# A change to a kernel

A Trainium2 kernel in Tile. Each change is traced through the code before it is run; then its result is given, and at the end why.

## The inputs

From the reference program:

~~~python
D_MODEL = 1024
BATCH = 1
SEQ = 512
DEPTH = 2
N_MIXERS = 2
N_HEADS = 16
HEAD_DIM = D_MODEL // N_HEADS
Q_BLOCK = 128
CONV_WIDTH = 3
D_FF = 4 * D_MODEL
PLE_DIM = 256
N_ATTN = (DEPTH + 1) // 2
N_CONV = DEPTH // 2
RMS_EPS = 1e-6
NEG_INF = -1e30
kernel_name = "fox_shortconv_hybrid_trunk"
_drawn_inputs = setup_inputs
def setup_inputs(seed: int = 0) -> dict:
    key = jax.random.key(seed)
    ks = jax.random.split(key, 14)
    f32 = jnp.float32
    nrm = lambda k, shape, scale: jax.random.normal(k, shape, f32) * scale
    x = jax.random.normal(ks[0], (BATCH, SEQ, D_MODEL), f32)
    p = jax.random.normal(ks[1], (DEPTH, BATCH, SEQ, PLE_DIM), f32)
    norm_g = 1.0 + nrm(ks[2], (DEPTH, 6, D_MODEL), 0.05)
    w_attn_in = nrm(ks[3], (N_ATTN, D_MODEL, 3 * D_MODEL + N_HEADS), D_MODEL ** -0.5)
    b_forget = 2.0 + nrm(ks[4], (N_ATTN, N_HEADS), 0.5)
    w_attn_out = nrm(ks[5], (N_ATTN, D_MODEL, D_MODEL), D_MODEL ** -0.5)
    w_conv_in = nrm(ks[6], (N_CONV, D_MODEL, 3 * D_MODEL), D_MODEL ** -0.5)
    conv_w = nrm(ks[7], (N_CONV, CONV_WIDTH, D_MODEL), CONV_WIDTH ** -0.5)
    w_conv_out = nrm(ks[8], (N_CONV, D_MODEL, D_MODEL), D_MODEL ** -0.5)
    w_mlp_up = nrm(ks[9], (DEPTH, D_MODEL, D_FF), D_MODEL ** -0.5)
    w_mlp_down = nrm(ks[10], (DEPTH, D_FF, D_MODEL), D_FF ** -0.5)
    w_ple_proj = nrm(ks[11], (DEPTH, PLE_DIM, D_MODEL), PLE_DIM ** -0.5)
    w_ple_gate = nrm(ks[12], (DEPTH, D_MODEL, D_MODEL), D_MODEL ** -0.5)
    return {"x": x, "p": p, "norm_g": norm_g, "w_attn_in": w_attn_in,
            "b_forget": b_forget, "w_attn_out": w_attn_out, "w_conv_in": w_conv_in,
            "conv_w": conv_w, "w_conv_out": w_conv_out, "w_mlp_up": w_mlp_up,
            "w_mlp_down": w_mlp_down, "w_ple_proj": w_ple_proj, "w_ple_gate": w_ple_gate}
def setup_inputs(seed=0):
    import zlib
    import numpy as np
    out = dict(_drawn_inputs(seed))
    spreads = {}
    factors = {}
    for name, (base, spread) in spreads.items():
        noise = np.random.default_rng([zlib.crc32(name.encode()), seed]).standard_normal(out[name].shape)
        drawn = base * np.exp(spread * noise) if base else spread * noise
        out[name] = __import__('jax').numpy.asarray(drawn.astype(out[name].dtype))
    for name, factor in factors.items():
        out[name] = (out[name] * factor).astype(out[name].dtype)
    return out
~~~

## The kernel

This version passes the check below.

~~~python
from contextlib import ExitStack
import concourse.bass as bass
import concourse.tile as tile
from concourse import mybir
from concourse._compat import with_exitstack
from concourse.masks import make_identity
F32 = mybir.dt.float32
F32R = mybir.dt.float32r
AF = mybir.ActivationFunctionType
ALU = mybir.AluOpType
PSUM = bass.MemoryType.PSUM
DRAM = bass.MemoryType.DRAM
P = 128
D = 1024
S = 512
H = 16
HD = 64
FF = 4096
KT = D // P
NB = S // P
EPS = 1e-6
NEG = -1e30
PUT_OFF = 46000
LAG = 2
AHEAD = 2
PAGES = 60
SUMS = 5
RAWS = 14
LEAD = 1
V_CHUNKS = ((768, 272), (0, 512), (512, 256))
SOON = 8
O_SOON = 1
FEW = 4
BLOCKS = ((0, 0), (1, 0), (0, 1), (1, 1), (2, 1), (3, 1), (2, 0), (3, 0))
EARLY = 4
TURNED = 2
BY_HAND = 2
LEFT = 10
LATE = 0
PRODUCTS = {
    1: ("A11", "B11"), 2: ("A12", "B21"), 3: ("S4", "B22"), 4: ("A22", "T4"),
    5: ("S1", "T1"), 6: ("S2", "T2"), 7: ("S3", "T3"),
}
STEPS = (1, 2, 4, 5, 6, 7, 3)
SEVENS = "cb"
QUARTERS = ("A11", "A12", "S2", "S1", "S3", "S4", "A22")
ON_POOL = ('S3', 'S4')
class Pair:
    def __init__(self, hi, lo):
        self.hi, self.lo = hi, lo
    def at(self, view):
        return Pair(view(self.hi), view(self.lo))
@with_exitstack
def trunk(ctx: ExitStack, tc, x, pT, g, wv, wqk, bf, wo, wci, wcq, cw, wco, wup, wdn, wpp, wpg, out):
    nc = tc.nc
    pool = lambda name, bufs, **k: ctx.enter_context(tc.tile_pool(name=name, bufs=bufs, **k))
    consts = pool("consts", 1)
    raws = pool("raws", RAWS)
    normed = pool("normed", 1)
    pages = pool("pages", PAGES)
    small = pool("small", 8)
    psum = pool("psum", 8, space=PSUM)
    dram = pool("dram", 1, space=DRAM)
    sums = pool("sums", SUMS)
    def page(name, dtype=F32):
        return pages.tile([P, S], dtype, tag="pg", name=name)
    def bank(name):
        return psum.tile([P, S], F32, tag="ps", name=name)
    def stat(name, n=1, dtype=F32):
        return small.tile([P, n], dtype, tag=f"st{n}", name=name, bufs=32 if n == 1 else 8)
    ident = consts.tile([P, P], F32, tag="ident", name="ident")
    make_identity(nc, ident)
    junk = consts.tile([P, S], F32, tag="junk", name="junk")
    neg_half = consts.tile([P, 1], F32, tag="neg_half", name="neg_half")
    nc.gpsimd.memset(neg_half, -0.5)
    loads, order, where, ready, fetched, begun = [], [], {}, {}, [], [0]
    derived, recipes = {}, {}
    last_norm = []
    def plan(key, src):
        where[key] = len(order)
        order.append((key, len(loads)))
        loads.append(src)
    def plan_sums(key, forms, quarters, sums):
        at = {}
        for name, src in quarters:
            at[name] = len(loads)
            loads.append(src)
        for name in forms:
            where[(*key, *name)] = len(order)
            order.append(((*key, *name), at.get(name, key)))
        recipes[key] = at, sums
    def plan_down(l, gr):
        key = "dn", l, gr
        at = {}
        for name, r, c in (("B11", 0, 0), ("B21", 1, 0), ("B22", 1, 1)):
            for p in range(2):
                at[name, p] = len(loads)
                loads.append(wdn[l, c, 4 * gr + 2 * p + r])
        for i in STEPS:
            for p in range(2):
                name = PRODUCTS[i][1]
                where[(*key, name, p)] = len(order)
                order.append(((*key, name, p), at.get((name, p), key)))
        recipes[key] = l, gr
    def add_up(l, gr):
        block = lambda r, c: wdn[l, c, 4 * gr + r : 4 * gr + r + 3 : 2].rearrange("k p c -> p k c")
        B11, B21, B12, B22 = (block(r, c) for c in range(2) for r in range(2))
        T = {}
        for name, first, second in (("T1", B11, B12), ("T3", B12, B22),
                                    ("T2", B22, "T1"), ("T4", B21, "T2")):
            T[name] = t = sums.tile([P, 2, S], F32, tag="sum", name=f"{name}_{l}_{gr}")
            nc.sync.dma_start(t, first)
            second = T[second] if isinstance(second, str) else second
            nc.gpsimd.dma_start(t, second, accum_op=ALU.add)
        for name, t in T.items():
            for p in range(2):
                derived["dn", l, gr, name, p] = t[:, p, :]
    def plan_sevens(key, srcs):
        plan_sums(
            key,
            [(f,) for f in QUARTERS],
            [((name,), src) for name, src in zip(("A11", "A12", "A21", "A22"), srcs)],
            [
                ((name,), (a,), (b,), op)
                for name, a, b, op in (
                    ("S1", "A21", "A22", ALU.add), ("S2", "S1", "A11", ALU.subtract),
                    ("S3", "A11", "A21", ALU.subtract), ("S4", "A12", "S2", ALU.subtract),
                )
            ],
        )
    def fetch(upto):
        while len(fetched) < min(upto, len(loads)):
            n = len(fetched)
            raw = raws.tile([P, S], F32, tag="raw", name=f"raw{n}")
            fetched.append(raw)
            src = loads[n]
            nc.sync.dma_start(raw[:, : src.shape[-1]], src)
    def derive(key):
        if key[0] == "dn":
            add_up(*recipes.pop(key))
            return
        at, sums = recipes.pop(key)
        fetch(max(at.values()) + 1)
        B = {name: fetched[n][:, :S] for name, n in at.items()}
        for name, a, b, op in sums:
            t = page("_".join(str(u) for u in (*key, *name)))
            derived[(*key, *name)] = t
            B[name] = t[:, :S]
            ins = nc.gpsimd.tensor_tensor(out=B[name], in0=B[a], in1=B[b], op=op)
            if last_norm:
                tc.add_manual_dep(
                    ins.ins, last_norm.pop().ins.name,
                    mybir.DependencyInfo(mybir.DependencyClass.Sync, mybir.DependencyReason.DATA),
                )
    def prepare(upto):
        while begun[0] < min(upto, len(order)):
            n = begun[0]
            begun[0] += 1
            key, at = order[n]
            for of in (key[:3], key[:2]):
                if of in recipes:
                    derive(of)
            hi, lo = page(f"wh{n}", F32R), page(f"wl{n}", F32R)
            if isinstance(at, tuple):
                raw, w = derived.pop(key), S
                eng = nc.gpsimd if key[0] == "dn" or key[-1] in ON_POOL else nc.vector
            else:
                fetch(at + 1)
                raw, eng, w = fetched[at], nc.vector, loads[at].shape[-1]
                fetched[at] = None
            split(hi[:, :w], lo[:, :w], raw[:, :w], eng)
            ready[key] = Pair(hi[:, :w], lo[:, :w])
    def wide(*key, soon=SOON):
        prepare(where[key] + 1 + soon)
        return ready[key]
    def narrow(*key, k, c, soon=SOON):
        c += k % 2 * 256
        return wide(*key, k // 2, soon=soon).at(lambda u: u[:, c : c + P])
    for l in range(2):
        if l == 0:
            for c, (_, width) in enumerate(V_CHUNKS):
                for k in range(KT * width // 512 if width < 272 else KT):
                    plan(("v", c, k), wv[c][k])
            for i in range(KT):
                for j in range(4):
                    plan(("qk", i, j), wqk[i, j])
            for k in range(KT):
                for n in range(2):
                    plan(("o", n, k), wo[n, k])
        else:
            for s, key in enumerate((("cu", 0), ("b", 0), ("cu", 1))):
                for j in range(4):
                    plan((*key, j), wci[s, j])
            for i in range(2, KT, 2):
                for name in "ucb":
                    s = "cub".index(name)
                    if name in SEVENS:
                        plan_sevens((name, i), [wcq[i // 2 - 1, s, j] for j in range(4)])
                    else:
                        for j in range(4):
                            plan((name, i, j), wcq[i // 2 - 1, s, j])
            for n in range(2):
                for k in range(KT):
                    plan(("co", n, k), wco[n, k])
        for gr in range(8):
            for i in range(2):
                for j in range(4):
                    plan(("up", l, 2 * gr + i, j), wup[l, 2 * gr + i, j])
            if gr < 7:
                plan_down(l, gr)
                continue
            for n in range(2):
                for f in range(4):
                    plan(("dn", l, gr, n, f), wdn[l, n, 4 * gr + f])
        for k in range(2):
            plan(("p", l, k), pT[l, :, k, :])
        for n in range(2):
            for k in range(2):
                plan(("pp", l, n, k), wpp[l, n, k])
        for n in range(2):
            for k in range(KT):
                plan(("pg", l, n, k), wpg[l, n, k])
    streamed, later = [0], []
    def put_off(key, work, columns=PUT_OFF):
        later.append((streamed[0] + columns, key, work))
    def due():
        while later and later[0][0] <= streamed[0]:
            later.pop(0)[2]()
    def need(*keys):
        while any(k in keys for _, k, _ in later):
            later.pop(0)[2]()
    def mm3(ps, a, b, start, stop):
        nc.tensor.matmul(ps, a.hi, b.hi, start=start, stop=False)
        nc.tensor.matmul(ps, a.lo, b.hi, start=False, stop=False)
        nc.tensor.matmul(ps, a.hi, b.lo, start=False, stop=stop)
        streamed[0] += 3 * ps.shape[-1]
        due()
    def split(hi, lo, src, eng=nc.vector):
        nc.scalar.copy(hi, src)
        eng.tensor_tensor(out=lo, in0=src, in1=hi.bitcast(F32), op=ALU.subtract)
    def gain(l, i):
        ts = [page(f"g{l}_{i}_{n}") for n in range(2)]
        for n in range(2):
            nc.sync.dma_start(
                ts[n][:, :S],
                g[6 * l + i : 6 * l + i + 1, n * S : (n + 1) * S].partition_broadcast(P),
            )
        return ts
    def rstd(parts, name):
        v, y = stat(f"{name}_v"), stat(f"{name}_y")
        nc.gpsimd.tensor_scalar(
            out=v, in0=parts[0], scalar1=parts[1], scalar2=EPS, op0=ALU.add, op1=ALU.add
        )
        nc.gpsimd.tensor_tensor(out=y, in0=v, in1=neg_half, op=ALU.pow)
        return y
    def squares(src, name):
        ss = stat(name)
        nc.scalar.activation(junk, src, AF.Square, scale=D**-0.5, accum_out=ss)
        return ss
    def stats(t, xs, name):
        return rstd([squares(xs[n][:, :S], f"{name}_q{n}_{t}") for n in range(2)], f"{name}_r{t}")
    def scaled(t, n, xs, r, gB, name):
        h = page(f"{name}_h{t}_{n}")
        last_norm[:] = [nc.vector.scalar_tensor_tensor(
            out=h[:, :S], in0=xs[n][:, :S], scalar=r, in1=gB[n][:, :S],
            op0=ALU.mult, op1=ALU.mult,
        )]
        return h
    def turned(t, n, h, name):
        ps = bank(f"{name}_p{t}_{n}")
        for j in range(4):
            nc.tensor.transpose(ps[:, j * P : (j + 1) * P], h[:, j * P : (j + 1) * P], ident)
        return ps
    def keep(t, n, ps, hT):
        to = lambda h: h[:, 4 * n : 4 * n + 4, t * P : (t + 1) * P]
        split(to(hT.hi), to(hT.lo), ps.rearrange("p (j c) -> p j c", j=4))
    def pre_norm(t, xs, gB, hT, name, also=lambda t, n, ps: None):
        r = stats(t, xs, name)
        hs = [scaled(t, n, xs, r, gB, name) for n in range(2)]
        def turn():
            for n in range(2):
                ps = turned(t, n, hs[n], name)
                keep(t, n, ps, hT)
                also(t, n, ps)
        put_off(t, turn)
    turned_x = Pair(
        *(normed.tile([P, KT, S], F32R, tag=f"hT{s}", name=f"hT{s}") for s in "hl")
    )
    def gained(m, gB, n, name, out=None):
        mg = page(name) if out is None else out
        nc.vector.tensor_tensor(out=mg[:, :S], in0=m, in1=gB[n][:, :S], op=ALU.mult)
        return mg
    def residual(t, mg, sums, xs, name):
        r = rstd(sums, f"{name}_r{t}")
        for n in range(2):
            nc.vector.scalar_tensor_tensor(
                out=xs[n][:, :S], in0=mg[n][:, :S], scalar=r, in1=xs[n][:, :S],
                op0=ALU.mult, op1=ALU.add,
            )
    def load_x(name, t):
        xs = [page(f"{name}{t}_{n}") for n in range(2)]
        for n in range(2):
            eng = nc.scalar if name == "xa" and n else nc.sync
            eng.dma_start(xs[n][:, :S], x[t * P : (t + 1) * P, n * S : (n + 1) * S])
        return xs
    def tokens_of(pair, t):
        return pair.at(lambda h: h[:, t * P : (t + 1) * P])
    def tokens(pair, k, t):
        return pair.at(lambda h: h[:, k, t * P : (t + 1) * P])
    def soon(t, n):
        return FEW if n else SOON
    def mixer_out(kind, lhs, xs, gB, then, opened):
        mgs, sums = {}, {}
        for t, n in BLOCKS:
            if (t, n) == (2, 0):
                prepare(where[kind, 1, KT - 1] + 1 + SOON)
            at = (t, n) in opened
            ps = opened.pop((t, n)) if at else bank(f"{kind}{n}_{t}")
            for k in range(KT - 1 if at else 0, KT):
                mm3(ps, lhs(k, t), wide(kind, n, k, soon=soon(t, n)), k == 0, k == KT - 1)
            sums[t, n] = squares(ps, f"{kind}s{n}_{t}")
            mgs[t, n] = gained(ps, gB, n, f"{kind}m{n}_{t}")
            if (t, 1 - n) in mgs:
                residual(t, *([d.pop((t, i)) for i in range(2)] for d in (mgs, sums)), xs[t],
                         f"{kind}r")
                then(t)
    def attention(hT, first_x, g0, by_hand):
        b_f = consts.tile([P, H], F32, tag="bf", name="b_f")
        vs = [[page(f"v{t}_{i}", F32R) for i in range(4)] for t in range(NB)]
        n_f = NB * H
        logit = stat("logit", n_f)
        lf = Pair(stat("lf_h", n_f, F32R), stat("lf_l", n_f, F32R))
        neg_c = dram.tile([NB, H, S], F32, tag="neg_c", name="neg_c")
        def logs():
            e, u, lg = stat("f_e", n_f), stat("f_u", n_f), stat("f_l", n_f)
            neg = stat("f_n", n_f)
            nc.vector.tensor_scalar(out=neg, in0=logit, scalar1=-1.0, scalar2=None, op0=ALU.mult)
            nc.vector.tensor_tensor(out=neg, in0=logit, in1=neg, op=ALU.min)
            nc.scalar.activation(e, neg, AF.Exp)
            nc.vector.tensor_scalar(out=u, in0=e, scalar1=1.0, scalar2=None, op0=ALU.add)
            nc.scalar.activation(lg, u, AF.Ln)
            rest, ru = stat("f_r", n_f), stat("f_ru", n_f)
            nc.vector.scalar_tensor_tensor(
                out=rest, in0=u, scalar=-1.0, in1=e, op0=ALU.add, op1=ALU.subtract
            )
            nc.vector.reciprocal(ru, u)
            nc.vector.tensor_tensor(out=rest, in0=rest, in1=ru, op=ALU.mult)
            nc.vector.tensor_tensor(out=lg, in0=lg, in1=rest, op=ALU.subtract)
            logf = stat("logf", n_f)
            nc.vector.scalar_tensor_tensor(
                out=logf, in0=logit, scalar=0.0, in1=lg, op0=ALU.min, op1=ALU.subtract
            )
            split(lf.hi, lf.lo, logf)
        def sums_of_logs(tri):
            ps_c = bank("ps_c")
            for b in range(NB):
                for half in (lf.hi, lf.lo):
                    nc.tensor.matmul(
                        ps_c[:H, b * P :], half[:, b * H : (b + 1) * H], tri[:, : S - b * P],
                        start=b == 0 and half is lf.hi, stop=b == NB - 1 and half is lf.lo,
                    )
            c_T = page("c_T")
            nc.vector.tensor_copy(c_T[:H, :S], ps_c[:H, :])
            for b in range(NB):
                n = (b + 1) * P
                t = page(f"neg_c{b}")
                nc.vector.tensor_scalar(
                    out=t[:H, :n], in0=c_T[:H, :n], scalar1=c_T[:H, b * P : b * P + 1],
                    scalar2=-1.0, op0=ALU.subtract, op1=ALU.mult,
                )
                nc.sync.dma_start(neg_c[b, :, :n], t[:H, :n])
        def values(c, t, soon=SOON, between=None):
            c0, width = V_CHUNKS[c]
            n_v = min(width, D - c0)
            ps = bank(f"v{c}_{t}")
            for k in range(KT):
                if width == 256:
                    w = wide("v", c, k // 2).at(lambda u: u[:, k % 2 * 256 : k % 2 * 256 + 256])
                else:
                    w = wide("v", c, k, soon=soon)
                if k == 5 and between:
                    between()
                mm3(ps[:, :width], tokens(hT, k, t), w, k == 0, k == KT - 1)
            def keep_v():
                if n_v < width:
                    nc.vector.tensor_tensor(
                        out=logit[:, t * H : (t + 1) * H], in0=ps[:, n_v:width], in1=b_f,
                        op=ALU.add,
                    )
                for c1 in range(0, n_v, 256):
                    src = ps[:, c1 : c1 + 256].rearrange("p (i e d) -> p i e d", e=2, d=HD)
                    block = vs[t][(c0 + c1) // 256].rearrange("p (i r) -> p i r", i=2)
                    for e in range(2):
                        hi = block[:, :, 192 * e : 192 * e + HD]
                        lo = block[:, :, 64 + 64 * e : 128 + 64 * e]
                        split(hi, lo, src[:, :, e, :])
            return keep_v
        stacked, probs, outs, both = {}, {}, {}, {}
        def project(i):
            heads = [[page(f"{n}{i}_{e}", F32R) for n in ("qs", "kh", "kl")] for e in range(2)]
            stacked[i] = heads
            for s in (1, 0):
                ps = bank(f"qk{i}_{s}")
                for k in range(KT):
                    mm3(
                        ps, narrow("qk", i, k=k, c=s * P),
                        hT.at(lambda h: h[:, k, :]), k == 0, k == KT - 1,
                    )
                    if k < KT - 1:
                        yield
                for e in range(2):
                    a, b = slice(64 * e, 64 * e + 64), slice(64 - 64 * e, 128 - 64 * e)
                    q, kh, kl = heads[e]
                    if s == 0:
                        nc.scalar.mul(q[a, :S], ps[a, :], HD**-0.5)
                        nc.vector.scalar_tensor_tensor(
                            out=q[b, :S], in0=ps[a, :], scalar=HD**-0.5,
                            in1=q[a, :S].bitcast(F32), op0=ALU.mult, op1=ALU.subtract,
                        )
                    else:
                        split(kh[a, :S], kl[a, :S], ps[a, :])
                        for h in (kh, kl):
                            nc.sync.dma_start(h[b, :S].bitcast(F32), h[a, :S].bitcast(F32))
                yield
        def bias(h):
            i, e = h // 2, h % 2
            if e == 0:
                both[i] = page(f"pr{i}")
            long, rest = page(f"prl{h}"), page(f"prr{h}")
            probs[h] = [
                rest[:, 384:512], both[i][:, 256 * e : 256 * e + 256], rest[:, :384], long[:, :S],
            ]
            for b, pr in enumerate(probs[h]):
                n = (b + 1) * P
                nc.sync.dma_start(pr, neg_c[b, h : h + 1, :n].partition_broadcast(P))
                nc.gpsimd.affine_select(
                    out=pr[:, b * P : n], in_=pr[:, b * P : n], compare_op=ALU.is_ge,
                    fill=NEG, base=0, pattern=[[-1, P]], channel_multiplier=1,
                )
        def scores(h, b):
            q, kh, kl = stacked[h // 2][h % 2]
            n = (b + 1) * P
            nm = max(n, 256)
            pr = probs[h][b]
            ps = bank(f"sc{h}_{b}")
            qb = q[:, b * P : n]
            nc.tensor.matmul(ps[:, :nm], qb, kh[:, :nm], start=True, stop=False)
            nc.tensor.matmul(ps[:, :nm], qb, kl[:, :nm], start=False, stop=True)
            nmx, sm, rs = (stat(f"{s}{h}_{b}") for s in ("nmx", "sm", "rs"))
            nc.vector.tensor_tensor_reduce(
                out=pr, in0=ps[:, :n], in1=pr, scale=-1.0, scalar=3e38, op0=ALU.add,
                op1=ALU.min, accum_out=nmx,
            )
            nc.scalar.activation(pr, pr, AF.Exp, bias=nmx, scale=-1.0, accum_out=sm)
            nc.vector.reciprocal(rs, sm)
            nc.gpsimd.tensor_scalar(out=pr, in0=pr, scalar1=rs, scalar2=None, op0=ALU.mult)
        weights, mixed = {}, {}
        def turn(h, j):
            ps = bank(f"pT{h}_{j}")
            for b in range(j, NB):
                nc.tensor.transpose(
                    ps[:, b * P : (b + 1) * P], probs[h][b][:, j * P : (j + 1) * P], ident
                )
            lo_q = min(j * P, S - 256)
            ph, pl = page(f"ph{h}_{j}", F32R), page(f"pl{h}_{j}", F32R)
            if lo_q < j * P:
                for z in (ph, pl):
                    nc.gpsimd.memset(z[:, lo_q : j * P].bitcast(F32), 0.0)
            split(ph[:, j * P : S], pl[:, j * P : S], ps[:, j * P :])
            weights[h, j] = (ph, pl)
        def mix(h, j):
            e = h % 2
            if j == 0:
                mixed[h] = bank(f"ps_o{h}")
                if e == 0:
                    outs[h // 2] = page(f"oT{h // 2}")
            ps_o = mixed[h]
            lo_q = min(j * P, S - 256)
            v = vs[j][h // 4][:, h % 4 * P : (h % 4 + 1) * P]
            ph, pl = weights.pop((h, j))
            nc.tensor.matmul(ps_o[:, lo_q:], v, ph[:, lo_q:S], start=j == 0, stop=False)
            nc.tensor.matmul(ps_o[:, lo_q:], v, pl[:, lo_q:S], start=False, stop=j == NB - 1)
            if j == NB - 1:
                a, b = slice(64 * e, 64 * e + 64), slice(64 - 64 * e, 128 - 64 * e)
                o2 = page(f"o2{h}")
                nc.scalar.copy(o2[a, :S], ps_o[b, :])
                nc.vector.tensor_tensor(
                    out=outs[h // 2][a, :S], in0=ps_o[a, :], in1=o2[a, :S], op=ALU.add
                )
                if e == 1:
                    complete.append(h // 2)
                    split_o()
        banks_o = {}
        oT, complete, streaming = [], [], [True]
        def split_o():
            if streaming:
                return
            if not oT:
                oT.append(turned_x)
            while complete:
                k = complete.pop(0)
                split(oT[0].hi[:, k, :], oT[0].lo[:, k, :], outs.pop(k)[:, :S])
        def out_part(ts, ks):
            streaming.clear()
            split_o()
            for k in ks:
                for t in ts:
                    for n in range(2):
                        if (t, n) not in banks_o:
                            banks_o[t, n] = bank(f"o{n}_{t}")
                        w = wide("o", n, k, soon=O_SOON)
                        mm3(banks_o[t, n], tokens(oT[0], k, t), w, k == 0, False)
                        yield
        def stream():
            for i in range(1, KT):
                yield from project(i)
            yield from out_part((0,), range(6))
            yield from out_part((1,), range(6))
            prepare(where["o", 1, KT - 1] + 1)
            yield from out_part((0, 1), (6,))
        nc.sync.dma_start(b_f, bf[0:1, :].partition_broadcast(P))
        name = "n0"
        E, done_v = mybir.EngineType, []
        def rows(t):
            r = stats(t, first_x[t], name)
            return [scaled(t, n, first_x[t], r, g0, name) for n in range(2)]
        def turn_rows(t, hs):
            for n in range(2):
                keep(t, n, turned(t, n, hs[n], name), hT)
        with tc.manual_schedule(engines={E.PE, E.DVE, E.Activation}):
            r = stats(0, first_x[0], name)
            prepare(3)
            hs = {0: [scaled(0, n, first_x[0], r, g0, name) for n in range(2)]}
            prepare(4)
            for n in range(2):
                keep(0, n, turned(0, n, hs[0][n], name), hT)
                prepare(5 + n)
            prepare(KT)
            hs[1] = rows(1)
            hs[2] = rows(2)
            for t in range(NB):
                between = (lambda: turn_rows(t + 1, hs[t + 1])) if t + 1 < NB else None
                done_v.append(values(0, t, 0, between))
                if t + 3 < NB:
                    hs[t + 3] = rows(t + 3)
                if t:
                    prepare(KT + 3 * t)
                    done_v.pop(0)()
        done_v.pop(0)()
        tri = page("tri", F32R)
        ones = page("ones")
        nc.gpsimd.memset(ones[:, :S], 1.0)
        nc.gpsimd.affine_select(
            out=ones[:, :S], in_=ones[:, :S], compare_op=ALU.is_ge, fill=0.0, base=0,
            pattern=[[1, S]], channel_multiplier=-1,
        )
        nc.vector.tensor_copy(tri[:, :S], ones[:, :S])
        logs()
        for t in range(NB):
            values(1, t)()
            if t == 2:
                sums_of_logs(tri)
        bias(0)
        bias(1)
        for t in range(NB):
            values(2, t)()
        for _ in project(0):
            pass
        main = stream()
        for _ in range(8):
            next(main)
        n_sc, done = 4 * H, 8
        for c in range(-8, n_sc + LAG):
            if c == n_sc - BY_HAND:
                by_hand.enter_context(tc.manual_schedule(engines={E.PE}))
            share = 2 * (c + 9) if c < n_sc - 16 else 112 + (c - n_sc + 17) * (28 - LEFT) // (15 + LAG)
            while done < share + AHEAD:
                next(main, None)
                done += 1
            if 0 <= c < n_sc:
                turn(c // 4, c % 4)
            if c >= LAG:
                mix((c - LAG) // 4, (c - LAG) % 4)
            if c + 8 < n_sc:
                scores((c + 8) // 4, c % 4)
            if c % 4 == 0 and 1 < (c + 8) // 4 + LEAD < H:
                bias((c + 8) // 4 + LEAD)
        for _ in main:
            pass
        return oT[0], banks_o
    def conv(hT, full):
        taps = consts.tile([P, KT, 3], F32, tag="taps", name="taps")
        nc.sync.dma_start(taps, cw)
        ys = []
        def project(key, s, name, lo, hi):
            need(*range(lo // P, hi // P))
            ps = bank(name)
            for k in range(KT):
                mm3(
                    ps[:, : hi - lo], narrow(*key, k=k, c=s * P),
                    hT.at(lambda h: h[:, k, lo:hi]), k == 0, k == KT - 1,
                )
            return ps
        T = {}
        def sums_of_tokens():
            for name, a, b in (("T1", "B12", "B11"), ("T2", "B22", "T1"),
                               ("T3", "B22", "B12"), ("T4", "B21", "T2")):
                for q in range(2):
                    full[name, q] = page(f"{name}f{q}")
                    t = full[name, q][:, :S]
                    nc.vector.tensor_tensor(
                        out=t, in0=full[a, q][:, :S], in1=full[b, q][:, :S], op=ALU.subtract
                    )
                    T[name, q] = Pair(page(f"{name}h{q}", F32R), page(f"{name}l{q}", F32R))
                    split(T[name, q].hi[:, :S], T[name, q].lo[:, :S], t)
        def second(name, k):
            if name[0] == "T":
                return T[name, k // 2].at(lambda u: u[:, k % 2 * 256 : k % 2 * 256 + 256])
            k, t = k + 4 * (name[1] == "2"), 256 * (name[2] == "2")
            return hT.at(lambda u: u[:, k, t : t + 256])
        def sevens(key, name):
            out = [page(f"{name}{e}") for e in range(2)]
            L, R = slice(0, 256), slice(256, S)
            def products(*pairs):
                ps = bank(f"{name}_{pairs[0][0]}")
                for (a, b), c in zip(pairs, (L, R)):
                    for k in range(4):
                        w = wide(*key, a).at(lambda u: u[:, k * P : (k + 1) * P])
                        mm3(ps[:, c], w, second(b, k), k == 0, k == 3)
                return ps
            add = lambda out, x, y: nc.vector.tensor_tensor(out=out, in0=x, in1=y, op=ALU.add)
            ps = products(("A11", "B11"), ("A12", "B21"))
            u = page(f"{name}u")
            u2, u34 = u[:, L], page(f"{name}v")
            nc.scalar.copy(u2, ps[:, L])
            add(out[0][:, L], ps[:, R], u2)
            p65 = products(("S2", "T2"), ("S1", "T1"))
            add(u2, p65[:, L], u2)
            add(u34[:, R], p65[:, R], u2)
            p73 = products(("S3", "T3"), ("S4", "B22"))
            add(u34[:, L], p73[:, L], u2)
            add(out[1][:, R], p65[:, R], u34[:, L])
            add(out[0][:, R], p73[:, R], u34[:, R])
            ps = products(("A22", "T4"))
            add(out[1][:, L], ps[:, L], u34[:, L])
            return out
        def taps_of(i, z, y, b, lo, hi):
            n = hi - lo
            a = page(f"za{i}_{lo}")
            nc.scalar.mul(a[:, :n], z[:, lo:hi], taps[:, i, 2:3])
            for w in (1, 0):
                c = max(2 - w - lo, 0)
                nc.vector.scalar_tensor_tensor(
                    out=a[:, c:n], in0=z[:, lo + c + w - 2 : hi + w - 2],
                    scalar=taps[:, i, w : w + 1], in1=a[:, c:n], op0=ALU.mult, op1=ALU.add,
                )
            nc.vector.tensor_tensor(out=a[:, :n], in0=b[:, :n], in1=a[:, :n], op=ALU.mult)
            split(y.hi[:, lo:hi], y.lo[:, lo:hi], a[:, :n])
        def times(out, x, y):
            nc.vector.tensor_tensor(out=out, in0=x, in1=y, op=ALU.mult)
        for i0 in range(0, KT, 2):
            zs = [page(f"z{i}") for i in (i0, i0 + 1)]
            both = [Pair(page(f"yh{i}", F32R), page(f"yl{i}", F32R)) for i in (i0, i0 + 1)]
            if i0 == 0:
                for lo, hi in ((0, 256), (256, 512)):
                    n = hi - lo
                    for e in range(2):
                        c = project(("cu", e), 0, f"c{e}_{lo}", lo, hi)
                        u = project(("cu", e), 1, f"u{e}_{lo}", lo, hi)
                        cs = page(f"cs{e}_{lo}")
                        nc.scalar.copy(cs[:, :n], c[:, :n])
                        times(zs[e][:, lo:hi], u[:, :n], cs[:, :n])
                        if e:
                            need(*range(NB))
                            if lo == 0:
                                sums_of_tokens()
                        b = project(("b", 0), e, f"b{e}_{lo}", lo, hi)
                        taps_of(e, zs[e], both[e], b, lo, hi)
            else:
                got = {}
                for name in "ucb":
                    if name in SEVENS:
                        got[name] = [o[:, :S] for o in sevens((name, i0), f"{name}{i0}")]
                    else:
                        got[name] = [
                            project((name, i0), e, f"{name}{i0 + e}", 0, S) for e in range(2)
                        ]
                    if name == "u" and name not in SEVENS:
                        us = [page(f"us{i0 + e}")[:, :S] for e in range(2)]
                        for e in range(2):
                            nc.scalar.copy(us[e], got["u"][e])
                        got["u"] = us
                    if name == "c":
                        for e in range(2):
                            times(zs[e][:, :S], got["c"][e], got["u"][e])
                for e in range(2):
                    taps_of(i0 + e, zs[e], both[e], got["b"][e], 0, S)
            ys += both
        return lambda k, t: tokens_of(ys[k], t)
    def mlp(l, hT, xs, then, late):
        acc = {}
        def square(out, r):
            nc.scalar.activation(out, r, AF.Square)
        def up(gr, done, soon=lambda f: SOON):
            for lo, hi in ((0, 256), (256, 512)) if gr == 0 else ((0, 512),):
                n = hi - lo
                for f in range(4):
                    need(*range(lo // P, hi // P), *(range(NB) if f == 3 else ()))
                    ps = bank(f"up{l}_{gr}_{f}_{lo}")
                    for k in range(KT):
                        mm3(
                            ps[:, :n], narrow("up", l, 2 * gr + f // 2, k=k, c=f % 2 * P, soon=soon(f)),
                            hT.at(lambda h: h[:, k, lo:hi]), k == 0, k == KT - 1,
                        )
                    r = page(f"r{l}_{gr}_{f}_{lo}")
                    nc.scalar.activation(r[:, :n], ps[:, :n], AF.Relu)
                    done(f, lo, hi, r)
        def halves(gr, f, names, src, A):
            w = S // 2 * len(names)
            part = Pair(*(page(f"{names[0]}{s}{l}_{gr}_{f}", F32R) for s in "hl"))
            split(part.hi[:, :w], part.lo[:, :w], src[:, :w])
            for name, c in zip(names, (slice(0, S // 2), slice(S // 2, S))):
                A[name, f // 2] = part.at(lambda h: h[:, c])
        def quarters(gr, f, q, s, A):
            L, R = slice(0, S // 2), slice(S // 2, S)
            sums = lambda out, a, b, op: nc.gpsimd.tensor_tensor(out=out, in0=a, in1=b, op=op)
            if f % 2 == 0:
                s[f] = page(f"s34{l}_{gr}_{f}")
                sums(s[f][:, L], q[f][:, R], q[f][:, L], ALU.subtract)
                return
            left, right = q[f - 1], q[f]
            halves(gr, f, ("A12", "A22"), right, A)
            s12, s34 = page(f"s12{l}_{gr}_{f}"), s[f - 1]
            sums(s12[:, L], right[:, R], left[:, R], ALU.subtract)
            sums(s12[:, R], s12[:, L], left[:, L], ALU.add)
            sums(s34[:, R], right[:, L], s12[:, R], ALU.subtract)
            halves(gr, f, ("S1", "S2"), s12, A)
            halves(gr, f, ("S3", "S4"), s34, A)
        def down(gr, A):
            for i in STEPS:
                a_name, b_name = PRODUCTS[i]
                banks = [bank(f"dn{l}_{gr}_{i}{s}") for s in range(2)]
                for p in range(2):
                    w = wide("dn", l, gr, b_name, p)
                    for s in range(2):
                        mm3(
                            banks[s], A[a_name, p].at(lambda h: h[:, s * P : (s + 1) * P]), w,
                            p == 0, p == 1,
                        )
                for s in range(2):
                    if gr == 0:
                        acc[i, s] = page(f"acc{l}_{i}_{s}")
                        nc.scalar.copy(acc[i, s][:, :S], banks[s])
                    else:
                        a = acc[i, s][:, :S]
                        nc.vector.tensor_tensor(out=a, in0=banks[s], in1=a, op=ALU.add)
        def combine():
            for s in range(2):
                for to, i, j, op in (
                    (2, 2, 1, ALU.add), (6, 6, 1, ALU.subtract), (7, 7, 6, ALU.add),
                    (4, 4, 7, ALU.subtract), (6, 6, 5, ALU.subtract), (3, 3, 6, ALU.add),
                    (5, 7, 5, ALU.subtract),
                ):
                    a, b, c = (acc[k, s][:, :S] for k in (to, i, j))
                    nc.gpsimd.tensor_tensor(out=a, in0=b, in1=c, op=op)
            return {
                (2 * half + s, n): acc[i, s]
                for s in range(2) for i, half, n in ((2, 0, 0), (3, 0, 1), (4, 1, 0), (5, 1, 1))
            }
        for gr in range(7):
            A, s, q = {}, {}, {f: page(f"q{l}_{gr}_{f}") for f in range(4)}
            def done(f, lo, hi, r):
                square(q[f][:, lo:hi], r[:, : hi - lo])
                if lo == 0 and f % 2 == 0:
                    halves(gr, f, ("A11",), q[f], A)
                if hi == S:
                    quarters(gr, f, q, s, A)
            up(gr, done)
            down(gr, A)
        total, hs, gB = combine(), [], []
        def done(f, lo, hi, r):
            h = Pair(*(page(f"h{s}{l}_{f}", F32R) for s in "hl"))
            nc.scalar.activation(h.hi[:, :S], r[:, :S], AF.Square)
            sq = page(f"q{l}_{f}")
            square(sq[:, :S], r[:, :S])
            nc.vector.tensor_tensor(
                out=h.lo[:, :S], in0=sq[:, :S], in1=h.hi[:, :S].bitcast(F32), op=ALU.subtract
            )
            hs.append(h)
            if f == LATE:
                gB.extend(late())
        up(7, done, lambda f: SOON + 2 * f)
        for t in range(NB):
            banks = [bank(f"dn{l}_7_{t}_{n}") for n in range(2)]
            for f, n in [(f, n) for f in range(4) for n in range(2)] if t == 0 else [
                (f, n) for n in range(2) for f in range(4)
            ]:
                w = wide("dn", l, 7, n, f, soon=14)
                mm3(banks[n], tokens_of(hs[f], t), w, f == 0, f == 3)
            for n in range(2):
                a = total[t, n][:, :S]
                nc.vector.tensor_tensor(out=a, in0=banks[n], in1=a, op=ALU.add)
            fs = [total[t, n][:, :S] for n in range(2)]
            sums = [squares(f, f"fs{l}_{t}_{n}") for n, f in enumerate(fs)]
            mg = [gained(f, gB, n, None, total[t, n]) for n, f in enumerate(fs)]
            residual(t, mg, sums, xs[t], f"mr{l}")
            then(t)
    def ple(l, hT, xs, gB, then):
        def proj(t, n):
            pe = bank(f"pp{l}_{n}_{t}")
            for k in range(2):
                mm3(
                    pe, tokens_of(wide("p", l, k), t),
                    wide("pp", l, n, k), k == 0, k == 1,
                )
            return pe
        early = []
        for i, (t, n) in enumerate(BLOCKS[:EARLY]):
            if i == TURNED:
                need(BLOCKS[0][0])
            early.append(proj(t, n))
        mgs, sums = {}, {}
        for t, n in BLOCKS:
            need(t)
            if (t, n) == (2, 0):
                prepare(where["pg", l, 1, KT - 1] + 1 + SOON)
            pe = early.pop(0) if early else None
            if pe is None and l == 1 and (t, n) == BLOCKS[-1]:
                pe = proj(t, n)
            ps = bank(f"pg{l}_{n}_{t}")
            for k in range(KT):
                w = wide("pg", l, n, k, soon=soon(t, n))
                mm3(ps, tokens(hT, k, t), w, k == 0, k == KT - 1)
            gate = page(f"gate{l}_{n}_{t}")
            nc.scalar.activation(gate[:, :S], ps, AF.Sigmoid)
            pe = pe or proj(t, n)
            e = page(f"e{l}_{n}_{t}")
            nc.vector.tensor_tensor(out=e[:, :S], in0=pe, in1=gate[:, :S], op=ALU.mult)
            sums[t, n] = squares(e[:, :S], f"es{l}_{n}_{t}")
            mgs[t, n] = gained(e[:, :S], gB, n, f"em{l}_{n}_{t}")
            if (t, 1 - n) in mgs:
                residual(t, *([d.pop((t, i)) for i in range(2)] for d in (mgs, sums)), xs[t],
                         f"er{l}")
                then(t)
    one = page("one")
    nc.vector.memset(one[:1, :P], 1.0)
    rows = [page(f"row{n}") for n in range(2)]
    for n in range(2):
        nc.gpsimd.dma_start(rows[n][:1, :], g[0:1, n * S : (n + 1) * S])
    with tc.manual_schedule(engines={mybir.EngineType.SP, mybir.EngineType.Activation}):
        first_x = [load_x("xa", 0)]
        fetch(4)
        first_x.append(load_x("xc", 1))
        fetch(KT)
        first_x += [load_x("xc", t) for t in (2, 3)]
    g0 = [bank(f"g0_{n}") for n in range(2)]
    for n in range(2):
        nc.tensor.matmul(g0[n], one[:1, :P], rows[n][:1, :], start=True, stop=True)
    kept = dram.tile([2, NB, 2, P, S], F32, tag="kept", name="kept")
    hT = turned_x
    by_hand = ExitStack()
    lhs, opened = attention(hT, first_x, g0, by_hand)
    oT = lhs
    lhs = lambda k, t: tokens(oT, k, t)
    kind = "o"
    xs = [load_x("xb", t) for t in range(NB)]
    for l in range(2):
        if l == 1:
            lhs, kind, opened = conv(hT, full), "co", {}
        g1, g2 = gain(l, 1), gain(l, 2)
        hT = turned_x
        mixer_out(
            kind, lhs, xs, g1, lambda t: pre_norm(t, xs[t], g2, hT, f"n2{l}"), opened
        )
        by_hand.close()
        h2 = hT
        hT = turned_x
        g4 = []
        for t in range(NB):
            for n in range(2):
                nc.sync.dma_start(kept[l, t, n], xs[t][n][:, :S])
        def late():
            for t in range(NB):
                for n in range(2):
                    xs[t][n] = page(f"xd{l}_{t}_{n}")
                    nc.sync.dma_start(xs[t][n][:, :S], kept[l, t, n])
            g3 = gain(l, 3)
            g4.extend(gain(l, 4))
            return g3
        mlp(l, h2, xs, lambda t: pre_norm(t, xs[t], g4, hT, f"n4{l}"), late)
        h4 = hT
        g5 = gain(l, 5)
        if l == 0:
            g0 = gain(1, 0)
            hT = turned_x
            full = {}
            def quarters(t, n, ps):
                for q in range(2):
                    at = f"B{n + 1}{t // 2 + 1}", q
                    if t % 2 == 0:
                        full[at] = page(f"{at[0]}f{q}")
                    to = full[at][:, :S].rearrange("p (k c) -> p k c", k=2)
                    nc.scalar.copy(
                        to[:, :, t % 2 * P : (t % 2 + 1) * P],
                        ps[:, q * 256 : q * 256 + 256].rearrange("p (k c) -> p k c", k=2),
                    )
            then = lambda t: pre_norm(t, xs[t], g0, hT, "n0b", quarters)
        else:
            def then(t):
                for n in range(2):
                    nc.sync.dma_start(
                        out[t * P : (t + 1) * P, n * S : (n + 1) * S], xs[t][n][:, :S]
                    )
        ple(l, h4, xs, g5, then)
def layout(x, p, norm_g, w_attn_in, b_forget, w_attn_out, w_conv_in, conv_w, w_conv_out,
           w_mlp_up, w_mlp_down, w_ple_proj, w_ple_gate):
    import numpy as np
    def tiles(w, k, c):
        K, C = w.shape
        t = w.reshape(K // (P * k), k, P, C // c, c).transpose(3, 0, 2, 1, 4)
        return t.reshape(C // c, K // (P * k), P, k * c)
    wa = np.asarray(w_attn_in)[0]
    got = {"x": np.asarray(x)[0], "g": np.asarray(norm_g).reshape(12, D)}
    got["pT"] = np.asarray(p)[:, 0].reshape(2, S, 2, P).transpose(0, 3, 2, 1)
    for c, (c0, w) in enumerate(V_CHUNKS):
        got[f"wv{c}"] = tiles(wa[:, 2 * D + c0 : 2 * D + c0 + w], 2 if w == 256 else 1, w)[0]
    qk = np.concatenate(
        [wa[:, :D].reshape(D, KT, P), wa[:, D : 2 * D].reshape(D, KT, P)], axis=2
    ).reshape(D, 2 * D)
    got["wqk"] = tiles(qk, 2, 256)
    got["bf"] = np.asarray(b_forget)
    got["wo"] = tiles(np.asarray(w_attn_out)[0], 1, S)
    b, c, u = (np.asarray(w_conv_in)[0].reshape(D, 3, KT // 2, 2, P)[:, s] for s in range(3))
    ci = np.stack([c[:, :, 0], u[:, :, 0], b[:, :, 0], b[:, :, 1], c[:, :, 1], u[:, :, 1]], axis=2)
    got["wci"] = tiles(ci.reshape(D, 3 * D), 2, 256)[:3]
    s3 = np.stack([c, u, b])[:, :, 1:].reshape(3, 2, 4, P, KT // 2 - 1, 2, P)
    sevens = s3.transpose(4, 0, 5, 1, 3, 2, 6).reshape(KT // 2 - 1, 3, 4, P, S)
    plain = s3.reshape(3, 4, 2, P, KT // 2 - 1, 2, P).transpose(4, 0, 1, 3, 2, 5, 6)
    plain = plain.reshape(KT // 2 - 1, 3, 4, P, S)
    is7 = np.array([s in SEVENS for s in "cub"])[None, :, None, None, None]
    got["wcq"] = np.where(is7, sevens, plain)
    got["cw"] = np.asarray(conv_w)[0].reshape(3, KT, P).transpose(2, 1, 0)
    got["wco"] = tiles(np.asarray(w_conv_out)[0], 1, S)
    up, dn = np.asarray(w_mlp_up), np.asarray(w_mlp_down)
    got["wup"] = np.stack([tiles(up[l], 2, 256) for l in range(2)])
    got["wdn"] = np.stack([tiles(dn[l], 1, S) for l in range(2)])
    got["wpp"] = np.stack([tiles(np.asarray(w_ple_proj)[l], 1, S) for l in range(2)])
    got["wpg"] = np.stack([tiles(np.asarray(w_ple_gate)[l], 1, S) for l in range(2)])
    return {k: np.ascontiguousarray(v) for k, v in got.items()}
def kernel(**inputs):
    import concourse.bacc as bacc
    from concourse.bass_utils import run_bass_kernel_spmd
    arrays = layout(**inputs)
    nc = bacc.Bacc("TRN2", target_bir_lowering=False, num_devices=1)
    aps = {
        n: nc.dram_tensor(f"in_{n}", a.shape, mybir.dt.from_np(a.dtype), kind="ExternalInput").ap()
        for n, a in arrays.items()
    }
    aps["wv"] = [aps.pop(f"wv{c}") for c in range(3)]
    out = nc.dram_tensor("out_0", (S, D), F32, kind="ExternalOutput").ap()
    with tile.TileContext(nc, schedule_with_timeline_sim=True) as tc:
        trunk(tc, **aps, out=out)
    r = run_bass_kernel_spmd(nc, [{f"in_{n}": a for n, a in arrays.items()}], core_ids=[0])
    return r.results[0]["out_0"].reshape(1, S, D)
~~~

## The check

Each version is built for the chip and then run in the instruction-level simulator with its race detector on. The run must end, and the outputs must be finite and agree with the reference within bounds. A version can fail by a data race, a semaphore race, a deadlock, NaN or inf, wrong values, a read of memory that it has not written, or a refusal by the build. The simulator fills memory that was never written with NaN and refuses most reads of bytes that still belong to an earlier tile. Tile gives a tile its slot at its first write; tiles of one tag take their slots in the order in which the code first writes them, while other ready work may be reordered; a deadlock over slots is found when the kernel is built.

## Change 1, to the kernel above

~~~diff
--- before.py
+++ after.py
@@ -24,7 +24,7 @@
 LAG = 2
 AHEAD = 2
 PAGES = 60
-SUMS = 5
+SUMS = 6
 RAWS = 14
 LEAD = 1
 V_CHUNKS = ((768, 272), (0, 512), (512, 256))
~~~

### Trace

1. The diff has one hunk. `SUMS = 5` becomes `SUMS = 6`. The constant is read only in `sums = pool("sums", SUMS)`, whose one tag is `"sum"`, allocated in `add_up` as `sums.tile([P, 2, S], F32, tag="sum", ...)`. No PSUM bank, index, shape or explicit semaphore is touched.

2. Size of the new slot. One `"sum"` tile holds 2 x 512 fp32 per partition, which is 4096 bytes. Five slots take 20480 bytes and six take 24576. The growth is 4096 bytes per partition, and the other pools are already large, so the total has to be formed in bytes.

3. Pool `consts`, bufs 1. `ident` is [P, 128] fp32, 512 bytes. `junk` is [P, 512], 2048. `neg_half` is 4, `b_f` is [P, 16], 64, and `taps` is [P, 8, 3], 96. The sum is 2724 bytes without any padding, or 2752 if the 4-byte tile is rounded to 32.

4. Pools `raws`, `normed` and `pages`. `raws` has 14 slots of [P, 512] fp32: 14 x 2048 = 28672. `normed` has tags `hTh` and `hTl`, each [P, 8, 512] in a 4-byte type: 2 x 16384 = 32768. `pages` has one tag `"pg"`, 60 slots of 2048: 122880. Each page has the same shape, so no larger tile raises the slot size.

5. Pool `small`. The call `tag=f"st{n}"` gives two tags. `st1` has `bufs=32` slots of 4 bytes, 128 unpadded or 1024 at 32 bytes each. `n_f = NB * H` is 64, so `st64` has 8 slots of 256 bytes, 2048. The sum is 2176 unpadded or 3072 padded. Pools `psum` and `dram` take no SBUF.

6. Total before the change, unpadded: 2724 + 28672 + 32768 + 122880 + 2176 + 20480 = 209700. Padded: 2752 + 28672 + 32768 + 122880 + 3072 + 20480 = 210624.

7. The limit. The Trainium skill's SBUF page gives 224 KiB active per partition on trn2, less 16 KiB for the DMA-descriptor scratch, which leaves about 208 KiB, or 212992 bytes. The version with five slots fits with 2368 bytes spare (padded) or 3292 (unpadded). Both figures agree with a kernel that builds.

8. Total after the change. Unpadded it is 213796, which is 804 bytes above 212992. Padded it is 214720, which is 1728 bytes above. Under either rounding rule the sum passes the limit.

9. Could pools share addresses, so that the sum overstates the need? Every pool is opened by `ctx.enter_context(tc.tile_pool(...))` on the one `ExitStack` of `trunk`, and all are closed only when `trunk` returns. `sums` is entered last and nothing has been released by then. The pools are therefore live together and the plain sum holds.

10. Could the scratch be absent, freeing 16 KiB? The kernel issues DMAs from GpSimd: `nc.gpsimd.dma_start(t, second, accum_op=ALU.add)` and the `rows` loads. The Trainium skill's DMA page says that software-generated descriptors live in rings in an SBUF carveout, so the reserve is in use. `kernel` builds `bacc.Bacc("TRN2", ...)` with no argument that shrinks it.

11. Would the sixth slot be a hazard if it fitted? `add_up` writes T1, T3, T2, T4 per group. With six slots, group 0 takes slots 0 to 3, group 1 takes 4, 5, 0, 1, and group 6 takes 0 to 3 again (tiles 24 to 27 modulo 6), if slots rotate. T2 reads T1 and T4 reads T2, all held within one group, and four live tiles need only four slots. The readers are the `split` calls through `derived.pop(key)`, traced by Tile, which orders slot reuse after them. An extra slot only loosens these waits, so neither a race nor a deadlock follows from it.

12. Weighing. The only effect that matters is space: 4096 bytes more against at most 3292 spare. The overflow does not depend on the schedule and is met during allocation, before any instruction runs. The residual doubt is the exact usable figure, given as approximately 208 KiB. The forecast is a refusal by the build for lack of SBUF.

Verdict before the run: the build refuses it (chance of passing: 6 in 100).

### Result

The version was refused by the build.

~~~text
ValueError: Not enough space for pool "sums" with 24 kb per partition, max_allocated=0 in MemoryType.SB. There was 22.15625 kb per partition left
  Pool allocated at kernel.py:56
  line 962, in kernel: trunk(tc, **aps, out=out)
~~~

## Trying a fix

Step 12 found this fault: pool `sums` asks 24 kb, 22.15625 kb is left, so 1888 bytes are missing. A repair must free that elsewhere and keep `SUMS = 6`. One `raws` slot gives 2048 bytes, and the 60 pages stay intact.

~~~diff
--- before.py
+++ after.py
@@ -26,5 +26,5 @@
 PAGES = 60
 SUMS = 6
-RAWS = 14
+RAWS = 13
 LEAD = 1
 V_CHUNKS = ((768, 272), (0, 512), (512, 256))
~~~

The space left rises to 24.15625 kb against 24 kb, a margin of 160 bytes. The risk is a deadlock over 13 raw slots. The opening fetches write 8 raws before any split, and `derive` needs 4 together; later fetches come just before their splits, so a reused slot waits only for earlier splits. The changed timing of the schedule is the remaining doubt. Chance of passing: 89 in 100.

The patched version passed the check.

The run confirms that 13 raw slots fit and that the schedule completes; it is not a run on a chip. The patch cures the fault and keeps `SUMS = 6`, giving up one slot of weight prefetch. "a reused slot waits only for earlier splits" is false: the raw of `A21` has no split, and the Pool sums read it. Nor does each later fetch come just before its split: `derive` fetches the raw of `A22` with the other three, and the six other forms of `QUARTERS` are prepared before its split. `PAGES = 59` would free as many bytes, but no run tested it.

## Why change 1 failed

The deciding rule is that pools live together must fit the partition: the usable figure of about 208 KiB comes from the Trainium skill's SBUF page, the amount left from the build. Before the change, `SUMS = 5` asked for 20480 bytes of the 22688 left, so 2208 stayed free and the kernel built.

On a chip. The build refuses this version, so no program exists and nothing reaches a chip.

The trace in hindsight. Steps 6 to 9 decided it and their conclusion holds: the sum of the live pools against the limit. Step 7 says "2368 bytes spare (padded) or 3292 (unpadded)"; the message implies 22688 - 20480 = 2208. Step 8 says "804 bytes above" and "1728 bytes above"; the true shortfall is 1888. The padded estimate is therefore 160 bytes too generous, and the message does not say whether in the pools or in the limit. The doubt of step 12 about the exact usable figure is settled as far as the verdict needs. Step 11, on slot reuse with six slots, was not reached in the failing version; the patched version, which keeps six, passed.

To carry over. When a change raises a pool's slot count or the size of its largest tile, add up all live pools in bytes per partition, with small slots rounded up to 32 bytes, and compare the growth with the space left. Here even the padded sum was 160 bytes too generous, so a verdict that turns on a few hundred bytes is uncertain until the build.
